# A change to a kernel

A Trainium2 kernel in Tile. Each change is traced through the code before it is run; then its result is given, and at the end why.

## The inputs

From the reference program:

~~~python
D_MODEL = 1024
BATCH = 1
SEQ = 2048
DEPTH = 1
EPS = 1e-6
D_MIX = D_MODEL
POOL_WINDOWS = (2, 4, 8, 16)
POOL_GROUPS = 4
D_POOL = D_MIX // 4
POOL_GROUP_DIM = D_POOL // POOL_GROUPS
D_SSD = D_MIX // 2
SSD_HEAD_DIM = 64
SSD_HEADS = D_SSD // SSD_HEAD_DIM
SSD_GROUPS = 2
SSD_STATE = 128
SSD_CONV = 4
SSD_CHUNK = 128
D_SSD_XBC = D_SSD + 2 * SSD_GROUPS * SSD_STATE
D_MLSTM = D_MIX // 4
MLSTM_HEAD_DIM = 64
MLSTM_HEADS = D_MLSTM // MLSTM_HEAD_DIM
MLSTM_CONV = 4
MLSTM_CHUNK = 128
D_FF = 2816
FFN_CONV = 3
IN_SIZES = (D_POOL, D_SSD, D_SSD_XBC, SSD_HEADS, 2 * D_MLSTM, D_MLSTM, D_MLSTM, MLSTM_HEADS, MLSTM_HEADS)
IN_COLS = D_POOL + D_SSD + D_SSD_XBC + SSD_HEADS + 4 * D_MLSTM + 2 * MLSTM_HEADS
kernel_name = "hybrid_pool_ssd_mlstm_convffn"
_first_inputs = setup_inputs
_narrow_inputs = setup_inputs
~~~

The reference program's inputs, by name, type and shape:

~~~text
x: float32 [1, 2048, 1024]
pre_mix_norm: float32 [1, 1024]
w_in: float32 [1, 1024, 2832]
pool_w: float32 [1, 4, 64, 64]
pool_b: float32 [1, 256]
pool_scale: float32 [1, 256]
ssd_conv_w: float32 [1, 4, 1024]
ssd_conv_b: float32 [1, 1024]
ssd_dt_bias: float32 [1, 8]
ssd_a_log: float32 [1, 8]
ssd_d: float32 [1, 8]
ssd_norm: float32 [1, 512]
mlstm_conv_w: float32 [1, 4, 512]
mlstm_conv_b: float32 [1, 512]
mlstm_i_bias: float32 [1, 4]
mlstm_f_bias: float32 [1, 4]
mlstm_norm: float32 [1, 256]
w_out: float32 [1, 1024, 1024]
post_mix_norm: float32 [1, 1024]
pre_ffn_norm: float32 [1, 1024]
ffn_w_up: float32 [1, 1024, 5632]
ffn_conv_w: float32 [1, 3, 5632]
ffn_conv_b: float32 [1, 5632]
ffn_w_down: float32 [1, 2816, 1024]
post_ffn_norm: float32 [1, 1024]
~~~

## The kernel

This version passes the check below. Parts that the changes do not touch are left out, as marked.

~~~python
from contextlib import ExitStack
import concourse.bass as bass
import concourse.tile as tile
from concourse import mybir
from concourse.masks import make_identity
from concourse._compat import with_exitstack
F32 = mybir.dt.float32
F32R = mybir.dt.float32r
BF16 = mybir.dt.bfloat16
AF = mybir.ActivationFunctionType
ALU = mybir.AluOpType
PSUM = bass.MemoryType.PSUM
P = 128
DM = 1024
SEQ = 2048
TB = 512
NB = SEQ // TB
NCK = TB // P
KT = DM // P
DFF = 2816
NFT = DFF // P
EPS = 1e-6
C_POOL, C_Z, C_X, C_B, C_C, C_DT, C_Q, C_K, C_VO, C_IF = (
    0, 256, 768, 1280, 1536, 1792, 1800, 2056, 2312, 2824)
class Ring:
    def __init__(self, pool, bufs=1, psum=False):
        self.pool, self.bufs, self.psum, self.tags = pool, bufs, psum, {}
    def adopt(self, tag, tiles):
        self.tags[tag] = [tiles, 0, None, None]
    def tile(self, shape, dtype, tag, name=None, bufs=None):
        n = 1
        for d in shape[1:]:
            n *= d
        if tag not in self.tags:
            self.tags[tag] = [[], 0, 512 if self.psum else n, P if self.psum else shape[0]]
        r = self.tags[tag]
        k = len(r[0]) if r[2] is None else bufs or self.bufs
        if len(r[0]) < k:
            r[0].append(self.pool.tile([r[3], r[2]], dtype, tag=f"{tag}_{len(r[0])}",
                                       name=f"{tag}_{len(r[0])}", bufs=1))
        t = r[0][r[1] % k]
        r[1] += 1
        t = t[:shape[0], :n]
        if len(shape) == 3:
            t = t.rearrange("p (a b) -> p a b", a=shape[1])
        elif len(shape) == 4:
            t = t.rearrange("p (a b c) -> p a b c", a=shape[1], b=shape[2])
        return t
# ... lines 49 to 55 left out
):
    nc = tc.nc
    V, S, G, T = nc.vector, nc.scalar, nc.gpsimd, nc.tensor
    x2d, xT2d, out2d = x[0], x_t[0], out[0]
    w_in, w_out, w_up, w_down = w_in[0], w_out[0], ffn_w_up[0], ffn_w_down[0]
    dram = ctx.enter_context(tc.tile_pool(name="dram", bufs=1, space=bass.MemoryType.DRAM))
    mixT_d = [dram.tile([DM, TB], F32, tag=f"mixT{s}", name=f"mixT{s}") for s in range(NB)]
    acs_d = [dram.tile([NCK * 8, P], F32, tag=f"acs{s}", name=f"acs{s}") for s in range(NB)]
    mx_d = [dram.tile([NCK * 4, P], F32, tag=f"mx{s}", name=f"mx{s}") for s in range(NB)]
    x2_d = [dram.tile([TB, DM], F32, tag=f"x2_{s}", name=f"x2_{s}") for s in range(NB)]
    hT_d = [dram.tile([DM, 2 * TB], F32, tag=f"hT{s}", name=f"hT{s}") for s in range(2)]
    T4_d = [dram.tile([512, TB], F32, tag=f"T4_{s}", name=f"T4_{s}") for s in range(2)]
    upS_d = [dram.tile([P, 2048], F32, tag=f"upS{j}", name=f"upS{j}") for j in range(NFT)]
    aop_d = [[dram.tile([P, 2 * TB], F32, tag=f"aop{k}_{i}", name=f"aop{k}_{i}") for i in range(7)]
             for k in range(NFT // 2)]
    c1_d = [dram.tile([P, DM], F32, tag=f"c1_{t}", name=f"c1_{t}") for t in range(8)]
    const = ctx.enter_context(tc.tile_pool(name="const", bufs=1))
    wpool = Ring(ctx.enter_context(tc.tile_pool(name="wpool", bufs=1)))
    shared = ctx.enter_context(tc.tile_pool(name="shared", bufs=1))
    T_mem = [shared.tile([P, 4, 2, TB], F32R, name=f"T{i}") for i in range(2)]
    acc_mem = [shared.tile([P, 4 * DM], F32, name=f"acc{i}") for i in range(2)]
    sh = Ring(shared, 3)
    sb = Ring(shared, 2)
    nw = {}
    for nm in ("post_mix", "pre_ffn"):
        nw[nm] = shared.tile([P, DM], F32, tag=nm, name=nm)
    junk = shared.tile([P, DM], BF16, name="junk")
    sh.adopt("acc", [m[:, i * DM:(i + 1) * DM] for m in acc_mem for i in range(4)])
    psm = Ring(ctx.enter_context(tc.tile_pool(name="psm", bufs=1, space=PSUM)), 4, True)
    pss = Ring(ctx.enter_context(tc.tile_pool(name="pss", bufs=1, space=PSUM)), 4, True)
    ident = const.tile([P, P], F32, name="ident")
    make_identity(nc, ident)
    mhalf = const.tile([P, 4], F32, name="mhalf")
    V.memset(mhalf, -0.5)
    def bc(ap, shape):
        return ap.broadcast_to(shape)
    def load_w(src, a, b, nsplit):
        raw = wpool.tile([P, a, b], F32, tag="wraw", name="wraw", bufs=2)
        nc.sync.dma_start(out=raw, in_=src)
        sp = wpool.tile([P, 2, a, b], F32R, tag="wsp", name="wsp", bufs=nsplit)
        S.copy(out=sp[:, 0], in_=raw)
        V.tensor_tensor(out=sp[:, 1], in0=raw, in1=sp.bitcast(F32)[:, 0], op=ALU.subtract)
        return sp
    def w_cols(w, k0, nk, c0, ncol):
        return w[k0 * P:(k0 + nk) * P, c0:c0 + ncol].rearrange("(k p) c -> p k c", p=P)
    def mm3(acc, lw, lx, first, last, goes_on=False):
        T.matmul(out=acc, lhsT=lw[0], rhs=lx[0], start=first, stop=False, skip_group_check=goes_on)
        T.matmul(out=acc, lhsT=lw[0], rhs=lx[1], start=False, stop=False, skip_group_check=goes_on)
        T.matmul(out=acc, lhsT=lw[1], rhs=lx[0], start=False, stop=last, skip_group_check=goes_on)
    def rstd_from(ss, n, shape, pool, tag, bufs=2):
        ve = pool.tile(shape, F32, tag=tag + "v", name="ve", bufs=bufs)
        V.tensor_scalar(out=ve, in0=ss, scalar1=1.0 / n, scalar2=EPS, op0=ALU.mult, op1=ALU.add)
        G.tensor_tensor(out=ve, in0=ve, in1=mhalf[:, :shape[1]], op=ALU.pow)
        return ve
    def split_transposed(y, dst, tok):
        for hf in range(2):
            ps = pss.tile([P, 4, P], F32, tag="sm", name="ps_tr")
            for j in range(4):
                kt = hf * 4 + j
                T.transpose(out=ps[:, j], in_=y[:, kt * P:(kt + 1) * P], identity=ident)
            d = dst[hf][:, :, :, tok * P:(tok + 1) * P]
            S.copy(out=d[:, :, 0], in_=ps)
            V.tensor_tensor(out=d[:, :, 1], in0=ps, in1=d[:, :, 0].bitcast(F32), op=ALU.subtract)
    with ExitStack() as actx:
        wm = Ring(actx.enter_context(tc.tile_pool(name="wm", bufs=1)), 1)
        sl = Ring(actx.enter_context(tc.tile_pool(name="sl", bufs=1)), 2)
        ac = actx.enter_context(tc.tile_pool(name="ac", bufs=1))
        wk = Ring(None)
        def carve(mem, *parts):
            o = 0
            for tag, n, size in parts:
                wk.tags.setdefault(tag, [[], 0, None, None])[0].extend(
                    mem[:, o + i * size:o + (i + 1) * size] for i in range(n))
                o += n * size
# ... lines 130 to 133 left out
        def load_x(s, ws=None):
            hT = []
            for q in range(4):
                if ws is not None and q % 2 == 0:
                    ws.append(load_w(w_cols(w_in, 2 * q, 4, C_B, 256), 4, 256, 3))
                raw = sh.tile([P, 2, TB], F32, tag="xt", name="xr")
                nc.sync.dma_start(out=raw, in_=xT2d[q * 256:(q + 1) * 256, s * TB:(s + 1) * TB]
                                  .rearrange("(k p) l -> p k l", p=P))
                for k in range(2):
                    kt = 2 * q + k
                    h = wk.tile([P, 2, TB], F32R, tag="hT", name="hT")
# ... lines 145 to 150 left out
        pmr = ac.tile([KT, P], F32, name="pmr")
        nc.sync.dma_start(out=pmr, in_=pre_mix_norm[0].rearrange("(t p) -> t p", p=P))
        pm_ = pss.tile([P, 512], F32, tag="sm", name="pm_")
        T.transpose(out=pm_[:, :KT], in_=pmr, identity=ident[:KT, :KT])
        premix = ac.tile([P, KT], F32, name="premix")
        V.tensor_copy(out=premix, in_=pm_[:, :KT])
        w_first = []
        hT = load_x(0, w_first)
        ones = ac.tile([P, P], F32, name="ones")
        V.memset(ones, 1.0)
        triU = ac.tile([P, P], F32, name="triU")
        G.affine_select(out=triU, in_=ones, pattern=[[1, P]], compare_op=ALU.is_ge, fill=0.0,
                        base=0, channel_multiplier=-1)
# ... lines 164 to 174 left out
        vrow = ac.tile([nrow, P], F32, name="vrow")
# ... lines 176 to 179 left out
        pv = pss.tile([P, 512], F32, tag="sm", name="pv")
        T.transpose(out=pv[:, :nrow], in_=vrow, identity=ident[:nrow, :nrow])
        vcol = ac.tile([P, nrow], F32, name="vcol")
        V.tensor_scalar(out=vcol[:, :66], in0=pv[:, :66], scalar1=0.5, scalar2=None, op0=ALU.mult)
        V.tensor_copy(out=vcol[:, 66:nrow], in_=pv[:, 66:nrow])
        pbs = ac.tile([P, 2], F32, name="pbs")
        V.tensor_tensor(out=pbs, in0=vcol[:, 66:68], in1=vcol[:, 68:70], op=ALU.mult)
        def conv_cols(t):
            if t < 8:
                return [vcol[:, k * 8 + t:k * 8 + t + 1] for k in range(4)], vcol[:, 48 + t:49 + t]
            t -= 8
            return [vcol[:, 32 + k * 4 + t:33 + k * 4 + t] for k in range(4)], vcol[:, 56 + t:57 + t]
        halo = ac.tile([P, 12, 3], F32, name="halo")
        G.memset(halo, 0.0)
        phalo = ac.tile([P, 2, 15], F32, name="phalo")
        G.memset(phalo, 0.0)
        a_bc = ac.tile([P, 8], F32, name="a_bc")
        d_bc = ac.tile([P, 8], F32, name="d_bc")
        gb = ac.tile([P, 16], F32, name="gb")
# ... lines 199 to 203 left out
        S.activation(out=a_bc, in_=a_bc, func=AF.Exp)
        V.tensor_scalar(out=a_bc, in0=a_bc, scalar1=-1.0, scalar2=None, op0=ALU.mult)
        wgr = ac.tile([P, KT, 16], F32, name="wgr")
        nc.gpsimd.dma_start(out=wgr[:, :, 0:8], in_=w_cols(w_in, 0, KT, C_DT, 8))
        nc.gpsimd.dma_start(out=wgr[:, :, 8:16], in_=w_cols(w_in, 0, KT, C_IF, 8))
        wg = ac.tile([P, KT, 32], F32R, name="wg")
        V.tensor_copy(out=wg[:, :, 0:16], in_=wgr)
        V.tensor_tensor(out=wg[:, :, 16:32], in0=wgr, in1=wg.bitcast(F32)[:, :, 0:16], op=ALU.subtract)
        fold = ac.tile([32, 16], F32, name="fold")
        V.tensor_tensor(out=fold, in0=ident[0:32, 0:16], in1=ident[0:32, 16:32], op=ALU.add)
        wbd = ac.tile([P, 2, P], F32, name="wbd")
# ... lines 215 to 218 left out
        icnt = ac.tile([P, 2, 16], F32, name="icnt")
# ... lines 220 to 226 left out
        st = ac.tile([P, 8, 64], F32, name="st")
        G.memset(st, 0.0)
        bd = ac.tile([P, 2, 2, 65], F32, name="bd")
        G.memset(bd, 0.0)
        mcar = ac.tile([P, 4], F32, name="mcar")
        G.memset(mcar, 0.0)
        def row_stats(s):
            ss = sl.tile([P, NCK], F32, tag="nss", name="ss")
            for tok in range(NCK):
                r = s * TB + tok * P
                xt = sh.tile([P, DM], F32, tag="xt", name="xt")
# ... lines 238 to 240 left out
            rsh = sl.tile([P, NCK], F32, tag="rsh", name="rsh")
            V.tensor_scalar(out=rsh, in0=rs, scalar1=0.5, scalar2=None, op0=ALU.mult)
            rb = wk.tile([P, TB], F32, tag="rb", name="rb", bufs=2)
# ... lines 244 to 246 left out
            pr = pss.tile([P, TB], F32, tag="sm", name="pr")
# ... lines 248 to 250 left out
        def hx(hT, kt):
            return hT[kt][:, 0], hT[kt][:, 1]
        def pair_cm(hT, c0):
            ps = [psm.tile([P, TB], F32, tag="mm", name="ps_pair") for _ in range(2)]
            for hf in range(2):
                w = w_first.pop(0) if w_first else load_w(w_cols(w_in, hf * 4, 4, c0, 256), 4, 256, 3)
                for j in range(2):
                    for k in range(4):
                        kt = hf * 4 + k
                        cs = slice(j * P, (j + 1) * P)
                        mm3(ps[j], (w[:, 0, k, cs], w[:, 1, k, cs]), hx(hT, kt), kt == 0, kt == KT - 1)
            return ps
        def cols_tm(hT, c0):
            ps = [psm.tile([P, 512], F32, tag="mm", name="ps_tm") for _ in range(NCK)]
            for q in range(4):
                w = load_w(w_cols(w_in, q * 2, 2, c0, 512), 2, 512, 3)
                for tok in range(NCK):
                    ts_ = slice(tok * P, (tok + 1) * P)
                    for k in range(2):
                        kt = q * 2 + k
                        hi, lo = hx(hT, kt)
                        mm3(ps[tok], (hi[:, ts_], lo[:, ts_]), (w[:, 0, k], w[:, 1, k]), kt == 0, kt == KT - 1)
            return ps
        def conv_silu(ps, rb, t, tag, bufs):
            w, b = conv_cols(t)
            u = wk.tile([P, TB + 15], F32, tag="u", name="u", bufs=3)
# ... lines 277 to 279 left out
            c = wk.tile([P, TB + 15], F32, tag="c", name="c", bufs=3)[:, :TB]
# ... lines 281 to 284 left out
            r = wm.tile([P, TB], F32, tag=tag, name="Pt", bufs=bufs)
# ... lines 286 to 288 left out
        def ck(tl, c):
            return tl[:, c * P:(c + 1) * P]
        def gates_mm(hT):
            pg = psm.tile([P, 512], F32, tag="mm", name="pg")
            for kt in range(KT):
                hi, lo = hx(hT, kt)
                T.matmul(out=pg[:32], lhsT=wg[:, kt], rhs=hi, start=kt == 0, stop=False)
                T.matmul(out=pg[:32], lhsT=wg[:, kt], rhs=lo, start=False, stop=kt == KT - 1)
            gT = wm.tile([32, TB], F32, tag="gT", name="gT", bufs=1)
            S.copy(out=gT, in_=pg[:32])
            return gT
        def gates(s, gT, rs):
            d = {}
            pg = pss.tile([P, NCK, 16], F32, tag="sm", name="pg2")
            for c in range(NCK):
                T.matmul(out=pg[:, c], lhsT=gT[:, c * P:(c + 1) * P], rhs=fold, start=True, stop=True)
            v = sl.tile([P, NCK, 16], F32, tag="gv", name="gv", bufs=1)
# ... lines 306 to 308 left out
            e = sl.tile([P, NCK, 16], F32, tag="ge", name="ge", bufs=1)
            V.scalar_tensor_tensor(out=e, in0=v, scalar=-1.0, in1=v, op0=ALU.mult, op1=ALU.min)
            S.activation(out=e, in_=e, func=AF.Exp)
            z = sl.tile([P, NCK, 16], F32, tag="gz", name="gz", bufs=1)
# ... lines 313 to 315 left out
            z2 = sl.tile([P, NCK, 16], F32, tag="gz2", name="gz2", bufs=1)
            V.tensor_tensor(out=z2, in0=z, in1=z, op=ALU.mult)
            p = sl.tile([P, NCK, 16], F32, tag="gp", name="gp")
# ... lines 319 to 325 left out
            al = sl.tile([P, NCK, 12], F32, tag="al", name="al", bufs=1)
            V.tensor_tensor(out=al[:, :, 0:8], in0=p[:, :, 0:8], in1=bc(a_bc.unsqueeze(1), [P, NCK, 8]), op=ALU.mult)
            V.tensor_scalar(out=al[:, :, 8:12], in0=p[:, :, 12:16], scalar1=-1.0, scalar2=None, op0=ALU.mult)
            pc = pss.tile([P, 2, NCK, 12], F32, tag="sm", name="pc")
            T.matmul(out=pc[:, 0], lhsT=triU, rhs=al, start=True, stop=True)
            T.matmul(out=pc[:, 1], lhsT=ones, rhs=al, start=True, stop=True)
            cs = sl.tile([P, 2, NCK, 12], F32, tag="cs", name="cs", bufs=1)
            V.tensor_copy(out=cs, in_=pc)
            ex = sl.tile([P, 3, NCK, 8], F32, tag="ex", name="ex")
# ... lines 335 to 339 left out
            def to_rows(src, n, dst):
                pr = pss.tile([P, P], F32, tag="sm", name="prow")
                T.transpose(out=pr[:n], in_=src, identity=ident)
                row = sl.tile([32, P], F32, tag="row", name="row", bufs=1)
                V.tensor_copy(out=row[:n], in_=pr[:n])
                nc.gpsimd.dma_start(out=dst, in_=row[:n])
            acc_ = sl.tile([P, 2, NCK, 8], F32, tag="acc_", name="acc_")
# ... lines 347 to 351 left out
            g = sl.tile([P, NCK, 4], F32, tag="g", name="g")
            V.tensor_tensor(out=g, in0=li, in1=b, op=ALU.subtract)
            pt = pss.tile([P, 512], F32, tag="sm", name="pt")
            T.transpose(out=pt[:16, :P], in_=g.rearrange("p c h -> p (c h)"), identity=ident)
            gr = sl.tile([16, P], F32, tag="gr", name="gr", bufs=1)
            V.tensor_copy(out=gr, in_=pt[:16, :P])
            cmr = sl.tile([16, P], F32, tag="cmr", name="cmr", bufs=1)
            V.tensor_tensor_scan(out=cmr, data0=gr, data1=gr, initial=-3.0e38, op0=ALU.max, op1=ALU.max)
            pm = pss.tile([P, 2, NCK, 4], F32, tag="sm", name="pm")
# ... lines 361 to 363 left out
            cm = sl.tile([P, 2, NCK, 4], F32, tag="cm", name="cm")
            V.tensor_copy(out=cm, in_=pm)
            mp = sl.tile([P, NCK, 4], F32, tag="mp", name="mp")
            ml = sl.tile([P, NCK, 4], F32, tag="ml", name="ml")
# ... lines 368 to 372 left out
            mx = sl.tile([P, NCK, 4], F32, tag="mx", name="mx")
            V.tensor_tensor(out=mx, in0=cm[:, 0], in1=mp, op=ALU.max)
            ar = sl.tile([P, 4, NCK, 4], F32, tag="ar", name="ar")
# ... lines 376 to 385 left out
        def ssd_chunk(s, c, d, xc, bcm, ccm):
            m = wk.tile([P, 8, P], F32, tag="ab", name="ab", bufs=2)
# ... lines 388 to 393 left out
            px = pss.tile([P, 8, 64], F32, tag="sm", name="px")
            for t in range(4):
                T.transpose(out=px[:, 2 * t:2 * t + 2].rearrange("p a b -> p (a b)"), in_=ck(xc[t], c), identity=ident)
            xd = wk.tile([P, 8, 64], F32, tag="xd", name="xd", bufs=2)
            V.tensor_tensor(out=xd, in0=px, in1=bc(d["dt"][:, c].unsqueeze(2), [P, 8, 64]), op=ALU.mult)
            yt = wk.tile([P, 8, 64], F32, tag="yt", name="yt", bufs=2)
            V.tensor_tensor(out=yt, in0=px, in1=bc(d_bc.unsqueeze(2), [P, 8, 64]), op=ALU.mult)
            dx = wm.tile([P, 8, 64], F32, tag="dx", name="dx", bufs=1)
            V.tensor_tensor(out=dx, in0=xd, in1=bc(d["dec"][:, c].unsqueeze(2), [P, 8, 64]), op=ALU.mult)
            pb = pss.tile([P, 2, P], F32, tag="sm", name="pb")
            for g in range(2):
                T.transpose(out=pb[:, g], in_=ck(bcm[g], c), identity=ident)
            bt = wm.tile([P, 2, P], F32, tag="bt", name="bt", bufs=2)
            S.copy(out=bt, in_=pb)
            psc = pss.tile([P, 2, P], F32, tag="sm", name="psc")
# ... lines 409 to 413 left out
            py = pss.tile([P, 8, 64], F32, tag="sm", name="py")
            for h in range(8):
                T.matmul(out=py[:, h], lhsT=m[:, h], rhs=xd[:, h], start=True, stop=True)
            po = pss.tile([P, 8, 64], F32, tag="sm", name="po")
# ... lines 418 to 420 left out
            yo = wm.tile([P, 8, 64], F32, tag="yo", name="yo", bufs=1)
            V.tensor_tensor(out=yo, in0=po, in1=bc(d["ea"][:, c].unsqueeze(2), [P, 8, 64]), op=ALU.mult)
            V.tensor_tensor(out=yt, in0=yt, in1=yo, op=ALU.add)
            pst = pss.tile([P, 8, 64], F32, tag="sm", name="pst")
# ... lines 425 to 429 left out
        def ssd_out(s, c, rs, yt, z2):
            yo = wm.tile([P, 8, 64], F32, tag="yo", name="yo", bufs=1)
            ytf = yt.rearrange("p a b -> p (a b)")
            V.scalar_tensor_tensor(out=ytf, in0=ytf, scalar=rs[:, c:c + 1], in1=z2[c], op0=ALU.mult, op1=ALU.mult)
            ss = sl.tile([P, 1], F32, tag="sss", name="ss")
# ... lines 435 to 437 left out
            pz = pss.tile([P, 4, P], F32, tag="sm", name="pz")
            for t in range(4):
                T.transpose(out=pz[:, t], in_=ytf[:, t * P:(t + 1) * P], identity=ident)
            mt = wm.tile([P, 4, P], F32, tag="mt", name="mt", bufs=2)
# ... lines 442 to 444 left out
        def mlstm_chunk(s, c, d, qc, kc, vo):
            v1 = vo[c][:, 0:260].rearrange("p (h e) -> p h e", h=4)
            m = wm.tile([P, 4, P], F32, tag="m", name="m", bufs=2)
# ... lines 448 to 453 left out
            for r in range(2):
                pq = pss.tile([P, 2, P], F32, tag="sm", name="pq")
# ... lines 456 to 460 left out
            pn = pss.tile([P, 4, 65], F32, tag="sm", name="pn")
            for h in range(4):
                T.matmul(out=pn[:, h], lhsT=m[:, h], rhs=v1[:, h], start=True, stop=True)
            pi = pss.tile([P, 4, 65], F32, tag="sm", name="pi")
            for p_ in range(2):
                T.matmul(out=pi[:, 2 * p_:2 * p_ + 2], lhsT=ck(qc[p_], c), rhs=bd[:, p_], start=True, stop=True)
            hn = wm.tile([P, 4, 65], F32, tag="hn", name="hn", bufs=2)
            V.tensor_tensor(out=hn, in0=pi, in1=bc(d["wi"][:, c].unsqueeze(2), [P, 4, 65]), op=ALU.mult)
            V.tensor_tensor(out=hn, in0=hn, in1=pn, op=ALU.add)
            pk = pss.tile([P, 2, P], F32, tag="sm", name="pk")
            for p_ in range(2):
                T.transpose(out=pk[:, p_], in_=ck(kc[p_], c), identity=ident)
            kt_ = wm.tile([P, 2, P], F32, tag="kt", name="kt", bufs=2)
            S.copy(out=kt_, in_=pk)
            kv = wm.tile([P, 4, 65], F32, tag="kv", name="kv", bufs=2)
            V.tensor_tensor(out=kv, in0=v1, in1=bc(d["wk"][:, c].unsqueeze(2), [P, 4, 65]), op=ALU.mult)
            pcs = pss.tile([P, 2, 2, 65], F32, tag="sm", name="pcs")
# ... lines 478 to 486 left out
        def mlstm_out(s, c, d, vo, hn):
            th = vo[c][:, 260:516].rearrange("p (h e) -> p h e", h=4)
            den = sl.tile([P, 4], F32, tag="den", name="den")
# ... lines 490 to 493 left out
            h1 = wm.tile([P, 4, 64], F32, tag="h1", name="h1", bufs=2)
# ... lines 495 to 497 left out
            ss = sl.tile([P, 4], F32, tag="mss", name="ss")
# ... lines 499 to 501 left out
            ph = pss.tile([P, 2, P], F32, tag="sm", name="ph")
            for p_ in range(2):
                T.transpose(out=ph[:, p_], in_=h1[:, 2 * p_:2 * p_ + 2].rearrange("p a b -> p (a b)"), identity=ident)
            mt = wm.tile([P, 2, P], F32, tag="mt2", name="mt2", bufs=2)
# ... lines 506 to 508 left out
        def pool_mix(s, ps, rb):
            for i in range(2):
                L = TB + 15
                u = wk.tile([P, L], F32, tag="u", name="pu", bufs=3)
# ... lines 513 to 515 left out
                pl = wk.tile([P, L], F32, tag="u", name="pl", bufs=3)[:, :TB]
                prev, sh = u, 1
                for g in range(2 * i + 2):
                    w = wk.tile([P, L], F32, tag="c", name="pw", bufs=3)
# ... lines 520 to 528 left out
                pp_ = psm.tile([P, TB], F32, tag="mm", name="ppl")
                T.matmul(out=pp_, lhsT=wbd[:, i], rhs=pl, start=True, stop=True)
                mt = wk.tile([P, L], F32, tag="c", name="mt3", bufs=3)[:, :TB]
# ... lines 532 to 534 left out
        for s in range(NB):
# ... lines 536 to 544 left out
            for c, ps in enumerate(cols_tm(hT, C_Z)):
                z = wm.tile([P, 512], F32, tag="z", name="z", bufs=4)
# ... lines 547 to 560 left out
            for c, ps in enumerate(cols_tm(hT, C_VO)):
                v = wm.tile([P, 516], F32, tag="vo", name="vo", bufs=4)
# ... lines 563 to 577 left out
    with ExitStack() as bctx:
        bm = bctx.enter_context(tc.tile_pool(name="bm", bufs=1))
        NU = 2 * NFT
        NKP = NFT // 2
        fcol = bm.tile([P, 4 * NU], F32, name="fcol")
        fhalo = bm.tile([P, NU, 2], F32, name="fhalo")
        btx = ExitStack()
        bt = btx.enter_context(tc.tile_pool(name="bt", bufs=1))
        T2, T3, T4, T5, T6 = (bt.tile([P, 4, 2, TB], F32R, name=f"T{i}") for i in range(2, 7))
        Tt = T_mem + [T2, T3, T4, T5, T6]
        Lm = bm.tile([P, 2048], F32, name="Lm")
        bsh = Ring(None)
# ... lines 590 to 595 left out
        def proj_tm(lhs, w, k0, nkt, hf):
            ps = [psm.tile([P, 512], F32, tag="mm", name="ps_dn") for _ in range(NCK)]
            for q in range(nkt // 2):
                w_ = load_w(w_cols(w, k0 + 2 * q, 2, hf * 512, 512), 2, 512, 3)
                for tok in range(NCK):
                    ts_ = slice(tok * P, (tok + 1) * P)
                    for k in range(2):
                        i = 2 * q + k
                        hi, lo = lhs(k0 + i)
                        mm3(ps[tok], (hi[:, ts_], lo[:, ts_]), (w_[:, 0, k], w_[:, 1, k]), i == 0, i == nkt - 1)
            return ps
        def rms_scale(t):
            ss = sb.tile([P, 1], F32, tag="ss", name="ss")
            S.activation(out=junk, in_=t, func=AF.Square, accum_out=ss)
            return rstd_from(ss, DM, [P, 1], sb, "n")
        def load_mix(s, mT):
            for q in range(4):
                raw = sh.tile([P, 2, TB], F32, tag="xt", name="mraw")
                nc.sync.dma_start(out=raw, in_=mixT_d[s][q * 256:(q + 1) * 256].rearrange("(k p) l -> p k l", p=P))
                ks = slice((q % 2) * 2, (q % 2) * 2 + 2)
                d = mT[q // 2][:, ks]
                S.copy(out=d[:, :, 0], in_=raw)
                V.tensor_tensor(out=d[:, :, 1], in0=raw, in1=d[:, :, 0].bitcast(F32), op=ALU.subtract)
        def out_proj(mT):
            mo = [sh.tile([P, DM], F32, tag="acc", name="mo") for _ in range(NCK)]
            lhs = lambda kt: (mT[kt // 4][:, kt % 4, 0], mT[kt // 4][:, kt % 4, 1])
            for hf in range(2):
                ps = proj_tm(lhs, w_out, 0, KT, hf)
                for tok in range(NCK):
                    S.copy(out=mo[tok][:, hf * 512:(hf + 1) * 512], in_=ps[tok])
            return mo
        def mid_norm(s, mo):
            ss = sb.tile([P, 2 * NCK], F32, tag="ss4", name="ss4", bufs=1)[:, :NCK]
# ... lines 629 to 634 left out
            for tok in range(NCK + 1):
                if tok < NCK:
                    t = mo[tok]
                    r = s * TB + tok * P
                    xt = sh.tile([P, DM], F32, tag="xt", name="xt")
# ... lines 640 to 645 left out
                if prev:
                    V.scalar_tensor_tensor(out=prev[0], in0=prev[0], scalar=prev[1][:, 0:1], in1=nw["pre_ffn"],
                                           op0=ALU.mult, op1=ALU.mult)
                prev = (t, rs)
        def to_T(s, mo):
            for tok in range(NCK):
                for hf in range(2):
                    y = mo[tok][:, hf * 512:(hf + 1) * 512]
                    ps = pss.tile([P, 4, P], F32, tag="sm", name="ps_tr")
                    for j in range(4):
                        T.transpose(out=ps[:, j], in_=y[:, j * P:(j + 1) * P], identity=ident)
                    y4 = y.rearrange("p (k l) -> p k l", k=4)
                    S.copy(out=y4, in_=ps)
                    c0 = (s % 2) * TB + tok * P
                    nc.gpsimd.dma_start(out=hT_d[s // 2][hf * 512:(hf + 1) * 512, c0:c0 + P]
                                        .rearrange("(k p) l -> p k l", p=P), in_=y4)
        def split(src, hi, lo):
            S.copy(out=hi, in_=src)
            V.tensor_tensor(out=lo, in0=src, in1=hi.bitcast(F32), op=ALU.subtract)
        TI = {"T2": 2, "B11": 3, "T1": 4, "T3": 0, "B21": 1, "T4": 5, "B22": 6}
        def prep_T(sb_, Tt):
            for kt in range(4):
                l1, l2 = Lm[:, 0:1024], Lm[:, 1024:2048]
                nc.sync.dma_start(out=l1, in_=hT_d[sb_][kt * P:(kt + 1) * P])
                nc.sync.dma_start(out=l2, in_=hT_d[sb_][(kt + 4) * P:(kt + 5) * P])
                a_, b_, c_, d_ = l1[:, :512], l1[:, 512:], l2[:, :512], l2[:, 512:]
                put = lambda n, x: split(x, Tt[TI[n]][:, kt, 0], Tt[TI[n]][:, kt, 1])
                put("B11", a_)
                V.tensor_tensor(out=a_, in0=b_, in1=a_, op=ALU.subtract)
                put("T1", a_)
                V.tensor_tensor(out=b_, in0=d_, in1=b_, op=ALU.subtract)
                put("T3", b_)
                put("B21", c_)
                V.tensor_tensor(out=a_, in0=d_, in1=a_, op=ALU.subtract)
                put("T2", a_)
                V.tensor_tensor(out=c_, in0=c_, in1=a_, op=ALU.subtract)
                nc.gpsimd.dma_start(out=T4_d[sb_][kt * P:(kt + 1) * P], in_=c_)
        def prep_T_last(sb_, Tt):
            for n, src in (("T4", T4_d[sb_]), ("B22", hT_d[sb_][512:1024, 512:1024])):
                t = Tt[TI[n]]
                nc.sync.dma_start(out=t[:, :, 1].bitcast(F32), in_=src.rearrange("(k p) l -> p k l", p=P))
                for h in range(2):
                    d = t[:, 2 * h:2 * h + 2]
                    S.copy(out=d[:, :, 0], in_=d[:, :, 1].bitcast(F32))
                    V.tensor_tensor(out=d[:, :, 1], in0=d[:, :, 1].bitcast(F32), in1=d[:, :, 0].bitcast(F32),
                                    op=ALU.subtract)
        UP = [("S2", "T2", "B"), ("A11", "B11", "A"), ("S1", "T1", "C"), ("S3", "T3", "B"),
              ("A12", "B21", "A"), ("A22", "T4", "D"), ("S4", "B22", "C")]
        US = {"S2": 0, "S1": 1, "S3": 2, "S4": 3}
        def up_operands(S_):
            pend = []
            for j in range(NFT):
                if S_ == 0:
                    g = wr.tile([P, 8, P], F32, tag="raw", name="g")
                    nc.sync.dma_start(out=g, in_=w_cols(w_up, 0, KT, j * P, P))
                    v = wr.tile([P, 8, P], F32, tag="raw", name="v")
                    nc.sync.dma_start(out=v, in_=w_cols(w_up, 0, KT, (NFT + j) * P, P))
                    f = lambda x: x.rearrange("p k c -> p (k c)")
                    o = {"A11": f(g[:, 0:4]), "A12": f(g[:, 4:8]), "S1": f(v[:, 0:4]), "A22": f(v[:, 4:8])}
                    for n in ("S3", "S2", "S4"):
                        o[n] = bsh.tile([P, 512], F32, tag="s", name="s")
                    G.tensor_tensor(out=o["S3"], in0=o["A11"], in1=o["S1"], op=ALU.subtract)
                    G.tensor_tensor(out=o["S1"], in0=o["S1"], in1=o["A22"], op=ALU.add)
                    G.tensor_tensor(out=o["S2"], in0=o["S1"], in1=o["A11"], op=ALU.subtract)
                    G.tensor_tensor(out=o["S4"], in0=o["A12"], in1=o["S2"], op=ALU.subtract)
                    for n in ("S2", "S1", "S3", "S4"):
                        nc.gpsimd.dma_start(out=upS_d[j][:, US[n] * 512:(US[n] + 1) * 512], in_=o[n])
                    for n, _, _ in UP:
                        w = wr.tile([P, 2, 512], F32R, tag="wu", name="wu")
                        split(o[n], w[:, 0], w[:, 1])
                        yield w
                else:
                    for n, _, _ in UP:
                        if not pend:
                            raw = wr.tile([P, 2, 512], F32, tag="raw", name="wraw2")
                        r = raw[:, len(pend)]
                        if n in US:
                            nc.sync.dma_start(out=r, in_=upS_d[j][:, US[n] * 512:(US[n] + 1) * 512])
                        else:
                            k0 = 0 if n == "A11" else 4
                            c0 = (NFT + j if n == "A22" else j) * P
                            nc.sync.dma_start(out=r.rearrange("p (k c) -> p k c", k=4), in_=w_cols(w_up, k0, 4, c0, P))
                        pend.append(r)
                        if len(pend) == 2:
                            w = wr.tile([P, 2, 2, 512], F32R, tag="wsp", name="wu")
                            split(raw, w[:, 0], w[:, 1])
                            yield w[:, :, 0]
                            yield w[:, :, 1]
                            pend = []
        def up(S_, Tt, between):
            ops = up_operands(S_)
            ahead = []
            a_e = None
            for j in range(NFT):
                bank = {}
                e = {}
                ug, uv = (bsh.tile([P, 2 * TB + 2], F32, tag="u", name="u") for _ in range(2))
                n1, n2 = slice(2, TB + 2), slice(TB + 2, 2 * TB + 2)
                for n, tn, b in UP:
                    w = next(ops)
                    new = b not in bank
                    if new:
                        r = psm if b in "AB" else pss
                        bank[b] = r.tile([P, TB], F32, tag="mm" if b in "AB" else "sm", name="ps_up")
                    ps, x = bank[b], Tt[TI[tn]]
                    for k in range(4):
                        ks = slice(k * P, (k + 1) * P)
                        mm3(ps, (w[:, 0, ks], w[:, 1, ks]), (x[:, k, 0], x[:, k, 1]), new and k == 0, k == 3, not new)
                    if n in ("S2", "A11"):
                        e[n] = bsh.tile([P, TB], F32, tag="e", name="e")
# ... lines 756 to 758 left out
                    if n == "S3":
                        e["S3"] = bsh.tile([P, TB], F32, tag="e", name="e")
                        V.tensor_tensor(out=e["S3"], in0=e["A11"], in1=ps, op=ALU.add)
                        V.tensor_tensor(out=uv[:, n2], in0=e["S3"], in1=bank["C"], op=ALU.add)
                    if n == "A12":
                        S.copy(out=ug[:, n1], in_=ps)
                    if n == "A22":
                        V.tensor_tensor(out=uv[:, n1], in0=e["S3"], in1=ps, op=ALU.add)
                    if n == "S4":
                        V.tensor_tensor(out=ug[:, n2], in0=e["S2"], in1=ps, op=ALU.add)
                if j == 0 and between:
                    between()
                cs = []
                for t, u, tag in ((j, ug, "cg"), (NFT + j, uv, "cv")):
                    G.tensor_copy(out=u[:, 0:2], in_=fhalo[:, t])
                    if S_ == 0:
                        G.tensor_copy(out=fhalo[:, t], in_=u[:, 2 * TB:2 * TB + 2])
                    c = bsh.tile([P, 2 * TB], F32, tag=tag, name="c")
                    S.activation(out=c, in_=u[:, 2:], func=AF.Identity, scale=fcol[:, 88 + t:89 + t],
                                 bias=fcol[:, 132 + t:133 + t])
                    for k in (1, 0):
                        V.scalar_tensor_tensor(out=c, in0=u[:, k:k + 2 * TB], scalar=fcol[:, k * NU + t:k * NU + t + 1],
                                               in1=c, op0=ALU.mult, op1=ALU.add)
                    if t == j:
                        S.activation(out=c, in_=c, func=AF.Gelu_apprx_tanh)
                    cs.append(c)
                a = cs[0]
                V.tensor_tensor(out=a, in0=a, in1=cs[1], op=ALU.mult)
                kp = j // 2
                if S_ == 0:
                    nc.gpsimd.dma_start(out=aop_d[kp][j % 2], in_=a)
                    continue
                if j % 2 == 0:
                    a_e = a
                    continue
                x21, x22 = a_e, a
                x11, x12, t3 = (bsh.tile([P, 2 * TB], F32, tag="at", name="at") for _ in range(3))
                nc.sync.dma_start(out=x11, in_=aop_d[kp][0])
                nc.sync.dma_start(out=x12, in_=aop_d[kp][1])
                V.tensor_tensor(out=t3, in0=x11, in1=x21, op=ALU.subtract)
                V.tensor_tensor(out=x21, in0=x21, in1=x22, op=ALU.add)
                V.tensor_tensor(out=x11, in0=x21, in1=x11, op=ALU.subtract)
                V.tensor_tensor(out=x12, in0=x12, in1=x11, op=ALU.subtract)
                for i, x_ in ((4, t3), (2, x21), (3, x11), (5, x12), (6, x22)):
                    nc.gpsimd.dma_start(out=aop_d[kp][i], in_=x_)
        def finish(s, tok, t):
            xt = sh.tile([P, DM], F32, tag="xt", name="xt")
            nc.sync.dma_start(out=xt, in_=x2_d[s][tok * P:(tok + 1) * P])
            rs = rms_scale(t)
            V.tensor_tensor(out=t, in0=t, in1=nw["post_ffn"], op=ALU.mult)
            V.scalar_tensor_tensor(out=t, in0=t, scalar=rs[:, 0:1], in1=xt, op0=ALU.mult, op1=ALU.add)
            r = s * TB + tok * P
            nc.sync.dma_start(out=out2d[r:r + P], in_=t)
        yv = w_down.rearrange("(k two p) c -> two p k c", two=2, p=P)
        h0, h1 = slice(0, 512), slice(512, DM)
        NT = 2 * NCK
        def product(au, ai, wload, ps, new, also=None):
            for u in range((NKP + 1) // 2):
                n = min(2, NKP - 2 * u)
                w = wr.tile([P, 2, 2, 512], F32R, tag="wsp", name="wd")[:, :, :n]
                split(wload(u, n), w[:, 0], w[:, 1])
                for i in range(n):
                    kp = 2 * u + i
                    ua = bsh.tile([P, 2, 2 * TB], F32R, tag=au, name="ua")
                    nc.sync.dma_start(out=ua[:, 1].bitcast(F32), in_=aop_d[kp][ai])
                    split(ua[:, 1].bitcast(F32), ua[:, 0], ua[:, 1])
                    for t in range(NT):
                        ts_ = slice(t * P, (t + 1) * P)
                        mm3(ps[t], (ua[:, 0, ts_], ua[:, 1, ts_]), (w[:, 0, i], w[:, 1, i]),
                            new and kp == 0, kp == NKP - 1, not new)
                    if also:
                        also(kp)
        def raw_w(n):
            return wr.tile([P, 2, 512], F32, tag="rawd", name="yraw")[:, :n]
        def w_quarter(two, cols, r=None):
            def load(u, n):
                r_ = raw_w(n)
                nc.sync.dma_start(out=r_, in_=yv[two][:, 2 * u:2 * u + n, cols])
                return r_
            return load
        def banks():
            return [r.tile([P, 512], F32, tag="mm" if r is psm else "sm", name="ps_d") for r in (psm, pss)
                    for _ in range(NCK)]
        def down_first(between):
            N = [sh.tile([P, DM], F32, tag="acc", name="n11") for _ in range(NT)]
            ps = banks()
            product("au4", 0, w_quarter(0, h0), ps, True)
            for t in range(NT):
                S.copy(out=N[t][:, h0], in_=ps[t])
            between()
            product("au4", 1, w_quarter(1, h0), ps, False)
            for t in range(NT):
                S.copy(out=N[t][:, h1], in_=ps[t])
                nc.sync.dma_start(out=c1_d[t], in_=N[t])
        def finish(tile_, left, right):
            xt = sh.tile([P, DM], F32, tag="xt", name="xt")
            r = tile_ * P
            nc.sync.dma_start(out=xt, in_=x2_d[r // TB][r % TB:r % TB + P])
            ss = sb.tile([P, 2], F32, tag="ss2", name="ss2")
            for i, t in enumerate((left, right)):
                S.activation(out=junk[:, :512], in_=t, func=AF.Square, accum_out=ss[:, i:i + 1])
            V.tensor_tensor(out=ss[:, 0:1], in0=ss[:, 0:1], in1=ss[:, 1:2], op=ALU.add)
            rs = rstd_from(ss[:, 0:1], DM, [P, 1], sb, "n")
            for c, t in ((h0, left), (h1, right)):
                V.scalar_tensor_tensor(out=t, in0=t, scalar=rs[:, 0:1], in1=nw["post_ffn"][:, c],
                                       op0=ALU.mult, op1=ALU.mult)
                V.tensor_tensor(out=xt[:, c], in0=t, in1=xt[:, c], op=ALU.add)
            nc.sync.dma_start(out=out2d[r:r + P], in_=xt)
        def down_rest():
            c21 = [acc_mem[0][:, t * 512:(t + 1) * 512] for t in range(NT)]
            c22 = [acc_mem[1][:, t * 512:(t + 1) * 512] for t in range(NT)]
            be = bctx.enter_context(tc.tile_pool(name="be", bufs=1))
            t1m, b12m = (be.tile([P, NKP, 512], F32, name=n) for n in ("t1m", "b12m"))
            c12m = be.tile([P, NT, 512], F32, name="c12m")
            c12 = [c12m[:, t] for t in range(NT)]
            bsh.adopt("au6", [t.rearrange("p a b c -> p (a b c)")[:, h * 2048:(h + 1) * 2048] for t in T_mem
                              for h in range(2)] + [be.tile([P, 2048], F32R, name=f"au{i}") for i in range(2)])
            t1 = lambda u, n: t1m[:, 2 * u:2 * u + n]
            b12 = lambda u, n: b12m[:, 2 * u:2 * u + n]
            def diff(o, x0, x1):
                V.tensor_tensor(out=o, in0=x0, in1=x1, op=ALU.subtract)
                return o
            def w_T1(u, n):
                r_ = w_quarter(0, h0)(u, n)
                nc.sync.dma_start(out=b12(u, n), in_=yv[0][:, 2 * u:2 * u + n, h1])
                return diff(t1(u, n), b12(u, n), r_)
            def w_T2(u, n):
                return diff(t1(u, n), w_quarter(1, h1)(u, n), t1(u, n))
            def w_T3(u, n):
                r_ = w_quarter(1, h1)(u, n)
                return diff(r_, r_, b12(u, n))
            def w_T4(u, n):
                r_ = w_quarter(1, h0)(u, n)
                return diff(r_, r_, t1(u, n))
            for t in range(NT):
                nc.sync.dma_start(out=c21[t], in_=c1_d[t][:, h0])
            ps = banks()
            product("au6", 2, w_T1, ps, True)
# ... lines 897 to 905 left out
            def finish_first(t):
                if t < NT:
                    c11 = bsh.tile([P, 512], F32, tag="s", name="c11")
                    nc.sync.dma_start(out=c11, in_=c1_d[t][:, h1])
                    finish(t, c11, c12[t])
# ... lines 911 to 925 left out
        for r0, n, src in ((0, 88, fw[0:88]), (88, 44, fw[88:132]),
# ... lines 927 to 929 left out
            pv = pss.tile([P, 512], F32, tag="sm", name="pv")
# ... lines 931 to 953 left out
        def after_first():
            to_T(3, mos[3])
            nc.gpsimd.dma_start(out=nw["post_ffn"], in_=post_ffn_norm[0].partition_broadcast(P))
# ... lines 957 to 962 left out
_INS = ["x", "x_t", "pre_mix_norm", "w_in", "pool_w", "pool_b", "pool_scale", "ssd_conv_w", "ssd_conv_b",
# ... lines 964 to 966 left out
_OUTS = [((1, SEQ, DM), "float32")]
def kernel(**inputs):
# ... lines 969 to 976 left out
    for name in _INS:
        a = _np.ascontiguousarray(inputs[name])
        arrays[f"in_{name}_dram"] = a
        args.append(nc.dram_tensor(f"in_{name}_dram", a.shape, _mybir.dt.from_np(a.dtype), kind="ExternalInput").ap())
    for i, (shape, dtype) in enumerate(_OUTS):
        dt = _mybir.dt.from_np(_np.dtype(dtype))
        args.append(nc.dram_tensor(f"out_{i}_dram", shape, dt, kind="ExternalOutput").ap())
# ... lines 984 to 989 left out
~~~

## The check

Each version is built for the chip and then run in the instruction-level simulator with its race detector on. The run must end, and the outputs must be finite and agree with the reference within bounds. A version can fail by a data race, a semaphore race, a deadlock, NaN or inf, wrong values, a read of memory that it has not written, or a refusal by the build. The simulator fills memory that was never written with NaN and refuses most reads of bytes that still belong to an earlier tile. Tile gives a tile its slot at its first write; tiles of one tag take their slots in the order in which the code first writes them, while other ready work may be reordered; a deadlock over slots is found when the kernel is built.

## Change 1, to the kernel above

~~~diff
--- before.py
+++ after.py
@@ -735,13 +735,60 @@
         def up(S_, Tt, between):
             ops = up_operands(S_)
             ahead = []
-            a_e = None
+            even = [None]
+            def conv(j, ug, uv):
+                cs = []
+                for t, u, tag in ((j, ug, "cg"), (NFT + j, uv, "cv")):
+                    G.tensor_copy(out=u[:, 0:2], in_=fhalo[:, t])
+                    if S_ == 0:
+                        G.tensor_copy(out=fhalo[:, t], in_=u[:, 2 * TB:2 * TB + 2])
+                    c = bsh.tile([P, 2 * TB], F32, tag=tag, name="c")
+                    S.activation(out=c, in_=u[:, 2:], func=AF.Identity, scale=fcol[:, 88 + t:89 + t],
+                                 bias=fcol[:, 132 + t:133 + t])
+                    for k in (1, 0):
+                        V.scalar_tensor_tensor(out=c, in0=u[:, k:k + 2 * TB], scalar=fcol[:, k * NU + t:k * NU + t + 1],
+                                               in1=c, op0=ALU.mult, op1=ALU.add)
+                    if t == j:
+                        S.activation(out=c, in_=c, func=AF.Gelu_apprx_tanh)
+                    cs.append(c)
+                a = cs[0]
+                V.tensor_tensor(out=a, in0=a, in1=cs[1], op=ALU.mult)
+                kp = j // 2
+                if S_ == 0:
+                    nc.gpsimd.dma_start(out=aop_d[kp][j % 2], in_=a)
+                    return
+                if j % 2 == 0:
+                    even[0] = a
+                    return
+                x21, x22 = even[0], a
+                x11, x12, t3 = (bsh.tile([P, 2 * TB], F32, tag="at", name="at") for _ in range(3))
+                nc.sync.dma_start(out=x11, in_=aop_d[kp][0])
+                nc.sync.dma_start(out=x12, in_=aop_d[kp][1])
+                V.tensor_tensor(out=t3, in0=x11, in1=x21, op=ALU.subtract)
+                V.tensor_tensor(out=x21, in0=x21, in1=x22, op=ALU.add)
+                V.tensor_tensor(out=x11, in0=x21, in1=x11, op=ALU.subtract)
+                V.tensor_tensor(out=x12, in0=x12, in1=x11, op=ALU.subtract)
+                for i, x_ in ((4, t3), (2, x21), (3, x11), (5, x12), (6, x22)):
+                    nc.gpsimd.dma_start(out=aop_d[kp][i], in_=x_)
+        def finish(s, tok, t):
+            xt = sh.tile([P, DM], F32, tag="xt", name="xt")
+            nc.sync.dma_start(out=xt, in_=x2_d[s][tok * P:(tok + 1) * P])
+            rs = rms_scale(t)
+            V.tensor_tensor(out=t, in0=t, in1=nw["post_ffn"], op=ALU.mult)
+            V.scalar_tensor_tensor(out=t, in0=t, scalar=rs[:, 0:1], in1=xt, op0=ALU.mult, op1=ALU.add)
+            r = s * TB + tok * P
+            nc.sync.dma_start(out=out2d[r:r + P], in_=t)
+            todo = None
             for j in range(NFT):
                 bank = {}
                 e = {}
                 ug, uv = (bsh.tile([P, 2 * TB + 2], F32, tag="u", name="u") for _ in range(2))
                 n1, n2 = slice(2, TB + 2), slice(TB + 2, 2 * TB + 2)
-                for n, tn, b in UP:
+                for i, (n, tn, b) in enumerate(UP):
+                    if i == 2 and todo:
+                        if j == 1 and between:
+                            between()
+                        conv(*todo)
                     w = next(ops)
                     new = b not in bank
                     if new:
@@ -766,49 +813,8 @@
                         V.tensor_tensor(out=uv[:, n1], in0=e["S3"], in1=ps, op=ALU.add)
                     if n == "S4":
                         V.tensor_tensor(out=ug[:, n2], in0=e["S2"], in1=ps, op=ALU.add)
-                if j == 0 and between:
-                    between()
-                cs = []
-                for t, u, tag in ((j, ug, "cg"), (NFT + j, uv, "cv")):
-                    G.tensor_copy(out=u[:, 0:2], in_=fhalo[:, t])
-                    if S_ == 0:
-                        G.tensor_copy(out=fhalo[:, t], in_=u[:, 2 * TB:2 * TB + 2])
-                    c = bsh.tile([P, 2 * TB], F32, tag=tag, name="c")
-                    S.activation(out=c, in_=u[:, 2:], func=AF.Identity, scale=fcol[:, 88 + t:89 + t],
-                                 bias=fcol[:, 132 + t:133 + t])
-                    for k in (1, 0):
-                        V.scalar_tensor_tensor(out=c, in0=u[:, k:k + 2 * TB], scalar=fcol[:, k * NU + t:k * NU + t + 1],
-                                               in1=c, op0=ALU.mult, op1=ALU.add)
-                    if t == j:
-                        S.activation(out=c, in_=c, func=AF.Gelu_apprx_tanh)
-                    cs.append(c)
-                a = cs[0]
-                V.tensor_tensor(out=a, in0=a, in1=cs[1], op=ALU.mult)
-                kp = j // 2
-                if S_ == 0:
-                    nc.gpsimd.dma_start(out=aop_d[kp][j % 2], in_=a)
-                    continue
-                if j % 2 == 0:
-                    a_e = a
-                    continue
-                x21, x22 = a_e, a
-                x11, x12, t3 = (bsh.tile([P, 2 * TB], F32, tag="at", name="at") for _ in range(3))
-                nc.sync.dma_start(out=x11, in_=aop_d[kp][0])
-                nc.sync.dma_start(out=x12, in_=aop_d[kp][1])
-                V.tensor_tensor(out=t3, in0=x11, in1=x21, op=ALU.subtract)
-                V.tensor_tensor(out=x21, in0=x21, in1=x22, op=ALU.add)
-                V.tensor_tensor(out=x11, in0=x21, in1=x11, op=ALU.subtract)
-                V.tensor_tensor(out=x12, in0=x12, in1=x11, op=ALU.subtract)
-                for i, x_ in ((4, t3), (2, x21), (3, x11), (5, x12), (6, x22)):
-                    nc.gpsimd.dma_start(out=aop_d[kp][i], in_=x_)
-        def finish(s, tok, t):
-            xt = sh.tile([P, DM], F32, tag="xt", name="xt")
-            nc.sync.dma_start(out=xt, in_=x2_d[s][tok * P:(tok + 1) * P])
-            rs = rms_scale(t)
-            V.tensor_tensor(out=t, in0=t, in1=nw["post_ffn"], op=ALU.mult)
-            V.scalar_tensor_tensor(out=t, in0=t, scalar=rs[:, 0:1], in1=xt, op0=ALU.mult, op1=ALU.add)
-            r = s * TB + tok * P
-            nc.sync.dma_start(out=out2d[r:r + P], in_=t)
+                todo = (j, ug, uv)
+            conv(*todo)
         yv = w_down.rearrange("(k two p) c -> two p k c", two=2, p=P)
         h0, h1 = slice(0, 512), slice(512, DM)
         NT = 2 * NCK
~~~

### Trace

1. The diff, in order.
 - Hunk 1, top of `up`: `a_e = None` becomes `even = [None]`. The convolution tail becomes a nested `conv(j, ug, uv)`, touching tags "u", "cg", "cv", "at", `fhalo`, and the DRAM tiles `aop_d[kp][...]`.
 - Hunk 1, next: `def finish(s, tok, t):` is moved up, between `conv` and the j loop.
 - Hunk 1, last: `todo = None`, and `for i, (n, tn, b) in enumerate(UP)` with a delayed `conv(*todo)` at `i == 2`, and `between()` at `j == 1`.
 - Hunk 2: the old tail and the old `finish` are removed, `todo = (j, ug, uv)` ends each trip, and `conv(*todo)` follows the loop.

2. `conv` against the old tail. The body has the same instructions. `continue` became `return`, and both leave the remainder for that j undone. `even[0] = a` then `even[0]` replaces `a_e`. For S_=1, j=0 stores the even product, and j=1 reads it as `x21` with its own `a` as `x22`. The operand for `G.tensor_copy` is `fhalo` in SBUF, as before, so GpSimd touches no PSUM. Taken alone, `conv` computes what the tail computed.

3. The delayed schedule, taken as the text intends it. On trip j=0, `todo` is None and nothing is convolved. On trip j=1, at i=2 (name "S1"), `between()` would run and then conv(0). On trip j=10, at i=2, conv(9) would run. After trip 21, `conv(21, ...)` would run. NFT = 2816/128 = 22, so all 22 j would be covered once.
 Does tag "u" have enough buffers for two trips at once? Trip j takes `ug, uv` before conv(j-1) reads its pair, so four pieces are live. The ring `bsh` starts as `Ring(None)` and its adopted lists are in left-out lines 590 to 595, so the count for "u" cannot be formed. That question stays open, and it matters only if the loop runs.

4. Which function owns the loop? Indentation decides. `def up(S_, Tt, between):` stands at 8 spaces, and its body at 12: `ops = up_operands(S_)`, `ahead = []`, `even = [None]`, `def conv(j, ug, uv):`. Then comes `def finish(s, tok, t):` at 8 spaces, the level of `def up` itself. A line at 8 spaces ends the body of `up`. The following lines at 12 spaces, `xt = sh.tile(...)` to `nc.sync.dma_start(out=out2d[r:r + P], in_=t)`, are the body of `finish`.
 The next lines, `todo = None` and `for j in range(NFT):`, are also at 12 spaces, with no return to `up` between them. They therefore continue `finish`. The hunk 2 lines `todo = (j, ug, uv)` at 16 and `conv(*todo)` at 12 belong to the same body.

5. Is that a Python error when the file is read? No. `finish` refers to `ops`, `conv`, `Tt` and `between` as free names, which are looked up only if the loop executes. The definition is accepted. `enumerate(UP)` and the unpacking are also valid syntax.

6. Does anything call this `finish`? Further down, `def finish(tile_, left, right):` is defined at the same level of 8 spaces and rebinds the name. The printed call, `finish(t, c11, c12[t])`, is inside `down_rest`, after the rebinding, and takes the later version. Nothing printed between the two definitions calls the first, only further definitions. The moved loop is therefore dead code, and its undefined names are never met.

7. What does `up` now emit? `up_operands(S_)` contains `yield`, so the call makes a generator and runs none of its body: no load of `w_up`, no write of `upS_d`. `ahead` and `even` are plain lists, and `conv` is defined but not called. `up` returns None without one instruction, for S_=0 and for S_=1 alike. The `between` argument is never invoked by it either.

8. Who else writes `aop_d`? The printed writers are `nc.gpsimd.dma_start(out=aop_d[kp][j % 2], in_=a)` and `nc.gpsimd.dma_start(out=aop_d[kp][i], in_=x_)`, with i in 4, 2, 3, 5, 6. Both are now inside `conv`, reached only from the dead loop. All 11 × 7 = 77 DRAM tiles of [128, 1024] F32 are left unwritten by the printed lines.

9. Who reads them? `product` does: `nc.sync.dma_start(out=ua[:, 1].bitcast(F32), in_=aop_d[kp][ai])`. In `down_first`, `product("au4", 0, w_quarter(0, h0), ps, True)` reads `aop_d[0][0]` on its first trip (u=0, i=0, kp=0). A middle trip, kp=5, reads `aop_d[5][0]`, and the last, kp=10, reads `aop_d[10][0]`. `product("au4", 1, ...)` then reads index 1, and `down_rest` begins with `product("au6", 2, w_T1, ps, True)`.
 Could some other write land in those bytes under that name first? Each has its own tag `aop{k}_{i}` in the `dram` pool with bufs=1, and no printed line aliases them. The read meets memory nobody wrote.

10. How would that show itself? Here no first write exists, so the load has no producer to depend on. If the load nevertheless ran, the bytes would be the NaN fill. The earlier event is the read itself; the NaN is only its consequence.

11. `between`. The calls to `up` are in left-out lines, so which call receives `after_first` is not visible. If it is an `up` call, `to_T(3, mos[3])` vanishes too, leaving the columns 512 to 1023 of `hT_d[1]` unwritten for `prep_T(1)`, and `nw["post_ffn"]` unloaded. That would be a second fault of the same kind, possibly met first, and does not change the class.

12. Remaining classes. Since `up` emits nothing, its reordering adds no new cross-engine access, no extra PSUM bank use and no slot cycle. Nothing waits on its instructions except through data that is not there. SBUF use does not grow. The Trainium skill does not say how an unwritten DRAM tile is treated.

13. Forecast. The certain fault, on every schedule, is that the whole up-projection loop fell into a `finish` that is later shadowed, so the down projection loads `aop_d` tiles that were never written. This should stop the version as a read of unwritten memory. NaN in the output is the runner-up, should the read be let through; the "u" buffer count is never exercised.

Verdict before the run: it reads memory that it has not written, or goes out of bounds (chance of passing: 2 in 100).

### Result

The version produced NaN or inf.

~~~text
NonfiniteError: aop2_0_113 has 131072 nan elements, 100%
~~~

## Trying a fix

Steps 4, 7 and 8 found this fault: `aop2_0_113` is `aop_d[2][0]`, and its 131072 NaN elements, 100%, are the whole 128 × 1024 tile. The loop must return to `up`; moving only the inserted `finish` below `conv(*todo)` keeps the delayed schedule.

~~~diff
--- before.py
+++ after.py
@@ -771,12 +771,4 @@
                 for i, x_ in ((4, t3), (2, x21), (3, x11), (5, x12), (6, x22)):
                     nc.gpsimd.dma_start(out=aop_d[kp][i], in_=x_)
-        def finish(s, tok, t):
-            xt = sh.tile([P, DM], F32, tag="xt", name="xt")
-            nc.sync.dma_start(out=xt, in_=x2_d[s][tok * P:(tok + 1) * P])
-            rs = rms_scale(t)
-            V.tensor_tensor(out=t, in0=t, in1=nw["post_ffn"], op=ALU.mult)
-            V.scalar_tensor_tensor(out=t, in0=t, scalar=rs[:, 0:1], in1=xt, op0=ALU.mult, op1=ALU.add)
-            r = s * TB + tok * P
-            nc.sync.dma_start(out=out2d[r:r + P], in_=t)
             todo = None
             for j in range(NFT):
@@ -816,4 +808,12 @@
                 todo = (j, ug, uv)
             conv(*todo)
+        def finish(s, tok, t):
+            xt = sh.tile([P, DM], F32, tag="xt", name="xt")
+            nc.sync.dma_start(out=xt, in_=x2_d[s][tok * P:(tok + 1) * P])
+            rs = rms_scale(t)
+            V.tensor_tensor(out=t, in0=t, in1=nw["post_ffn"], op=ALU.mult)
+            V.scalar_tensor_tensor(out=t, in0=t, scalar=rs[:, 0:1], in1=xt, op0=ALU.mult, op1=ALU.add)
+            r = s * TB + tok * P
+            nc.sync.dma_start(out=out2d[r:r + P], in_=t)
         yv = w_down.rearrange("(k two p) c -> two p k c", two=2, p=P)
         h0, h1 = slice(0, 512), slice(512, DM)
~~~

The loop belongs to `up` again, so all 22 calls of `conv` write `aop_d`. The delayed call stands before the first printed writes of the next `ug` and `uv` and before bank "C" is taken. The new risk is `between()` on trip 1: pieces tagged "e" and "s" of that trip are written before it, and left-out adoptions may overlap `mos[3]`. A pass is more likely than not. Chance of passing: 82 in 100.

The patched version passed the check.

The run confirms that the loop is back in `up` and the delayed schedule passes; the patched version was not run on a chip. The patch cures the fault and gives up nothing; deleting the rebound `finish` would serve too. "all 22 calls of `conv` write `aop_d`" holds for `S_ == 0`: for `S_ == 1` an even j returns first. That "e" is written before `between()`, which call of `up` receives it ("s" is written only for `S_ == 0`), and the possible overlap with `mos[3]`, rest on left-out lines.

## Why change 1 failed

By Python's block rule, a line indented no deeper than a `def` ends that function's body; where that line is itself a `def`, as here, the deeper lines that follow are its body. Free names are looked up only when a body runs, and `def finish(tile_, left, right):` rebinds the name, so the build met no error. A chip would be harmed too (not run): by the code the down projection would multiply whatever those DRAM bytes held. In the kernel before the change the same `finish` was harmless because it stood after the loop.

The trace in hindsight. The forecast was right about the cause; step 4 decided it, and steps 6 to 9 carried it to the unwritten tiles. One step is false in its outcome: step 13, "should stop the version as a read of unwritten memory". The result was NaN, which step 13 kept as "runner-up" and step 10 had named as the fill.

Step 3's "so four pieces are live" is too strong by the printed lines: the new pair is first written at "S3" and "A12", after `conv` has read the old pair. The adopted count stays unseen; the patched version passed with it. Step 11 rested on left-out lines, so its second fault stays open.

To carry over. When a change puts a `def`, or any other line, into the middle of a function's body, compare its indentation with the enclosing `def`, and check that the lines after it still belong to the function that is called.
